# A change to a kernel

A Trainium2 kernel in raw Bass. Each change is traced through the code before it is run; then its result is given, and at the end why.

## The inputs

From the reference program:

~~~python
D_MODEL = 2048
BATCH = 1
SEQ = 512
DEPTH = 1
CHUNK = 64
Q_BLOCK = 128
N_HEADS = 16
Q_LORA = 512
KV_LORA = 512
QK_NOPE = 128
QK_ROPE = 64
V_HEAD = 128
MLA_WIDTH = N_HEADS * V_HEAD
ROPE_THETA = 10000.0
LRU_WIDTH = D_MODEL
LRU_BLOCKS = 16
LRU_BLOCK_DIM = LRU_WIDTH // LRU_BLOCKS
CONV_K = 4
LRU_C = 8.0
PLE_DIM = 256
EPS = 1e-6
IN_SIZES = (Q_LORA, KV_LORA, QK_ROPE, MLA_WIDTH, LRU_WIDTH, LRU_WIDTH, D_MODEL, D_MODEL)
IN_TOTAL = sum(IN_SIZES)
IN_SPLITS = tuple(int(s) for s in np.cumsum(IN_SIZES)[:-1])
kernel_name = "hybrid_mla_rglru_gated_merge"
_drawn_inputs = setup_inputs
def setup_inputs(seed: int = 0) -> dict:
    key = jax.random.key(seed)
    ks = jax.random.split(key, 32)
    f32 = jnp.float32
    def nrm(k, shape, fan_in):
        return jax.random.normal(k, shape, f32) * (fan_in ** -0.5)
    def gain(k, shape):
        return 1.0 + 0.02 * jax.random.normal(k, shape, f32)
    x = jax.random.normal(ks[0], (BATCH, SEQ, D_MODEL), f32)
    p = jax.random.normal(ks[1], (DEPTH, BATCH, SEQ, PLE_DIM), f32)
    offset = jax.random.randint(ks[2], (BATCH, 1), 0, 4096, dtype=jnp.int32)
    positions = offset + jnp.arange(SEQ, dtype=jnp.int32)[None, :]
    u = jax.random.uniform(ks[3], (DEPTH, LRU_WIDTH), f32, 0.9, 0.999)
    a0 = u ** (1.0 / LRU_C)
    lru_lambda = jnp.log(a0) - jnp.log1p(-a0)
    return {
        "x": x,
        "p": p,
        "positions": positions,
        "attn_norm": gain(ks[4], (DEPTH, D_MODEL)),
        "w_in": nrm(ks[5], (DEPTH, D_MODEL, IN_TOTAL), D_MODEL),
        "q_a_norm": gain(ks[6], (DEPTH, Q_LORA)),
        "w_q_b": nrm(ks[7], (DEPTH, Q_LORA, N_HEADS * (QK_NOPE + QK_ROPE)), Q_LORA),
        "kv_a_norm": gain(ks[8], (DEPTH, KV_LORA)),
        "w_kv_b": nrm(ks[9], (DEPTH, KV_LORA, N_HEADS * (QK_NOPE + V_HEAD)), KV_LORA),
        "conv_w": nrm(ks[10], (DEPTH, CONV_K, LRU_WIDTH), CONV_K),
        "conv_b": 0.01 * jax.random.normal(ks[11], (DEPTH, LRU_WIDTH), f32),
        "w_rg": nrm(ks[12], (DEPTH, LRU_BLOCKS, LRU_BLOCK_DIM, LRU_BLOCK_DIM), LRU_BLOCK_DIM),
        "b_rg": 0.01 * jax.random.normal(ks[13], (DEPTH, LRU_WIDTH), f32),
        "w_ig": nrm(ks[14], (DEPTH, LRU_BLOCKS, LRU_BLOCK_DIM, LRU_BLOCK_DIM), LRU_BLOCK_DIM),
        "b_ig": 0.01 * jax.random.normal(ks[15], (DEPTH, LRU_WIDTH), f32),
        "lru_lambda": lru_lambda,
        "w_o_mla": nrm(ks[16], (DEPTH, MLA_WIDTH, D_MODEL), MLA_WIDTH),
        "w_o_lru": nrm(ks[17], (DEPTH, LRU_WIDTH, D_MODEL), LRU_WIDTH),
        "w_out": nrm(ks[18], (DEPTH, D_MODEL, D_MODEL), D_MODEL),
        "ple_norm": gain(ks[19], (DEPTH, D_MODEL)),
        "w_ple_gate": nrm(ks[20], (DEPTH, D_MODEL, D_MODEL), D_MODEL),
        "w_ple": nrm(ks[21], (DEPTH, PLE_DIM, D_MODEL), PLE_DIM),
        "final_norm": gain(ks[22], (D_MODEL,)),
    }
def setup_inputs(seed=0):
    import zlib
    import numpy as np
    out = dict(_drawn_inputs(seed))
    spreads = {}
    factors = {'attn_norm': 8.0,
     'q_a_norm': 8.0,
     'kv_a_norm': 8.0,
     'conv_b': 15.438,
     'b_rg': 64.0,
     'b_ig': 64.0,
     'ple_norm': 64.0,
     'final_norm': 7.988,
     'p': 3.193,
     'w_ple_gate': 4.781,
     'w_ple': 3.193}
    for name, (base, spread) in spreads.items():
        noise = np.random.default_rng([zlib.crc32(name.encode()), seed]).standard_normal(out[name].shape)
        drawn = base * np.exp(spread * noise) if base else spread * noise
        out[name] = __import__('jax').numpy.asarray(drawn.astype(out[name].dtype))
    for name, factor in factors.items():
        out[name] = (out[name] * factor).astype(out[name].dtype)
    return out
~~~

## The kernel

This version passes the check below. Parts that the changes do not touch are left out, as marked.

~~~python
from contextlib import ExitStack
import numpy as np
import concourse.bass as bass
from concourse import mybir
F32 = mybir.dt.float32
F32R = mybir.dt.float32r
I32 = mybir.dt.int32
ALU = mybir.AluOpType
ACT = mybir.ActivationFunctionType
AX_X = mybir.AxisListType.X
P = 128
EPS = 1e-6
# ... lines 13 to 15 left out
QK_ROPE = 64
# ... lines 17 to 19 left out
class Chain:
    def __init__(self, eng, sem):
        self.eng, self.sem, self.n = eng, sem, 0
        self.i, self.stride, self.start = 0, 0, 0
    def __call__(self, ins, wait=True):
# ... lines 25 to 28 left out
    def enter(self, i, stride):
        self.i, self.stride, self.start = i, stride, self.n
    def leave(self, trips):
        assert self.n - self.start == self.stride, f"a body has {self.n - self.start} steps"
        self.n = self.start + self.stride * trips
        self.i, self.stride = 0, 0
def trunk_layer(nc, x, p, positions, vectors, conv_w, w_in, w_q_b, w_kv_b, w_rg, w_ig, w_o_mla, w_o_lru,
                w_out, w_ple_gate, w_ple, final_norm, rope_const, out):
    S, D = x.shape
    PLE = p.shape[1]
    LORA = w_q_b.shape[0]
    HEADS = w_q_b.shape[1] // (QK_NOPE + QK_ROPE)
    TT = S // P
    KD = D // P
    KL = LORA // P
    KP = PLE // P
    W = 512
    NG = D // W
    RING = 4
    RAWC = 4
    SCALE = 1.0 / float(np.sqrt(QK_NOPE + QK_ROPE))
    assert S == W and TT == 4 and KD == 16 and KL == 4 and HEADS == 16 and NG == 4 and KP == 2
    COL_Q, COL_KV, COL_KR = 0, LORA, 2 * LORA
    COL_GMLA = COL_KR + QK_ROPE
    COL_U = COL_GMLA + D
    COL_GLRU = COL_U + D
    COL_M = COL_GLRU + D
# ... lines 56 to 63 stand in the diff
    C_Y = C_ATT + NG * 3 * KL
    C_O = C_Y + 2 * NG * KD
    C_E = C_O + NG * KD
# ... lines 67 to 81 stand in the diff
    V_QA, V_KVA = 6 * KD, 6 * KD + KL
    N1 = 6 * KD + 2 * KL
    V_CW = N1
# ... lines 85 to 91 stand in the diff
        def sb(name, shape, dt=F32):
            return ctx.enter_context(nc.sbuf_tensor(name, shape, dt))
        def sem(name):
            return ctx.enter_context(nc.semaphore(name))
        def lay(*tensors):
            with ExitStack() as place:
                return [place.enter_context(nc.sbuf_tensor(n, s, d)) for n, s, d in tensors]
        sb("line_pad", [P, 96])
        with ExitStack() as place:
            wblock = [place.enter_context(nc.sbuf_tensor(f"wblock{n}", [P, 4, 2 * P], F32)) for n in range(3)]
            tw1 = place.enter_context(nc.sbuf_tensor("tw1", [P, 4, 2, P], F32))
            cut2 = place.enter_context(nc.sbuf_tensor("cut2", [P, 2, 7, 2, P], F32R))
# ... lines 104 to 106 left out
        stage = sb("stage", [P, 4, W])
# ... lines 108 to 111 left out
        vec = sb("vec", [P, N1 + N2])
        sp8 = sb("sp8", [P, KD])
        nsp8 = sb("nsp8", [P, KD])
        spt = sb("spt", [P, 4, KD])
# ... lines 116 to 122 left out
        R1, R2 = 2 * KD * S, 2 * KD * S
        hhi, hlo, xraw, sqj, praw, vrow, pthi, ptlo = lay(
# ... lines 125 to 128 left out
        _, shi, slo, cut0, cut1, tw0, _ = lay(
            ("seven_r1", [P, R1], F32),
            ("shi", [P, 4, KD // 2, H], F32R), ("slo", [P, 4, KD // 2, H], F32R),
# ... lines 132 to 143 stand in the diff
            ("kvhi", [P, KL, S], F32R), ("kvlo", [P, KL, S], F32R),
            ("cosT", [P, S], F32), ("sinT", [P, S], F32),
            ("latq", [P, KL, S], F32), ("latkv", [P, KL, S], F32), ("tsw", [P, S], F32), ("krz", [P, S], F32),
# ... lines 147 to 151 left out
        (qnhi, qnlo, knhi, knlo, vhi, vlo, prob, pjhi, pjlo, _, _, qrf, qr) = lay(
            ("qnhi", [P, 4, S], F32R), ("qnlo", [P, 4, S], F32R),
            ("knhi", [P, 4, S], F32R), ("knlo", [P, 4, S], F32R),
            ("vhi", [P, TT, W], F32R), ("vlo", [P, TT, W], F32R),
            ("prob", [P, 10 * P], F32), ("pjhi", [P, 10 * P], F32R), ("pjlo", [P, 10 * P], F32R),
            ("att_pad", [P, R1 - 24 * S - 30 * P], F32), ("att_r2", [P, R2], F32),
# ... lines 158 to 164 left out
        _, plep, gfin = lay(("ple_r1", [P, R1], F32), ("plep", [P, NG, TT, W], F32), ("gfin", [P, D], F32))
        ps = ctx.enter_context(nc.psum_tensor("ps", [P, 8, 512], F32))
# ... lines 167 to 169 left out
        out_ready = [sem(f"out_ready{n}") for n in range(TT)]
        block_landed = [sem(f"block_landed{n}") for n in range(3)]
        x_landed = [sem(f"x_landed{n}") for n in range(TT)]
        released = [sem("released0"), sem("released1")]
# ... lines 174 to 184 stand in the diff
         qr_lo, s_done, nb_ready, exp_done, p_ready, t_done, pj_hi, pj_lo, pv_done, o_out, o_split,
         l_split, sig_landed, y_out, m_split, xr_landed, x1_ready, x1t_done, x1_hi, x1_lo, ple_landed,
# ... lines 187 to 197 left out
        X_SET = (0, 1, 0, 1)
        cuts, tws = (cut0, cut1, cut2), (tw0, tw1)
# ... lines 200 to 209 stand in the diff
            return i * (i + 1) // 2 * P
        TURN = {0: (0, 0, 0), 1: (1, 0, 4 * P), 3: (1, 3 * P, 7 * P), 2: (2, 0, 8 * P)}
# ... lines 212 to 222 left out
        def _(sp):
# ... lines 224 to 239 left out
            def two_groups(c0, i, sources):
                for g, (w, col) in enumerate(sources):
                    for j in range(4):
                        r = c0 // RAWC + 4 * g + j
                        slot_free(r, i, 8)
                        sp.dma_start(raw[:, r % 2], block_rows(w, col, j)).then_inc(raw_landed[r % 2], 16)
# ... lines 246 to 265 stand in the diff
            for n, (what, j) in enumerate((("m", 0), ("m", 1), ("qr", 0), ("m", 2), ("qr", 1), ("m", 3))):
                r = C_M3 // RAWC + n
# ... lines 268 to 296 left out
        def _(pool):
# ... lines 298 to 319 left out
        def _(act):
            step = Chain(act, act_step)
            def split(c, i=0, stride=0):
                if c >= C_END:
                    return
                if c % RAWC == 0:
                    act.wait_ge(raw_landed[c // RAWC % 2], landed(c, i, stride))
                if c >= RING:
                    act.wait_ge(chunk_used, i * stride + (c - RING + 1))
                act.activation(whi[:, c % RING], raw[:, c // RAWC % 2, c % RAWC], ACT.Copy).then_inc(hi_ready, 1)
# ... lines 330 to 355 left out
            def x_turned(n):
                for k in range(4 * n, 4 * n + 4):
                    act.wait_ge(turned, 3 + k)
                    act.activation(hhi[:, k], ps[:, 4 * X_SET[n] + k % 4], ACT.Copy,
                                   scale=vec[:, V_ATTN + k:V_ATTN + k + 1]).then_inc(h_hi, 1)
# ... lines 361 to 392 left out
            for g in range(2):
                for k in range(KD):
# ... lines 395 to 397 left out
                    if n >= 0 and n % 2 == 0 and n < 16:
                        at = (slice(None), n // 4, slice(4 * (n // 2 % 2), 4 * (n // 2 % 2) + 4))
                        act.wait_ge(s_whole, n // 2 + 1)
                        act.activation(shi[at], swhole[at], ACT.Copy).then_inc(s_hi, 1)
                if g == 0:
                    merge_gate(0)
            def copy_first(u):
# ... lines 405 to 435 stand in the diff
                    for c in range(C_LRU, C_LRU + RING):
                        split(c)
                if n >= 6 and n % 4 == 2:
                    copy_first(n // 4 - 1)
                if n < BATCHES:
                    act.wait_ge(sums_ready, n + 1)
                    act.activation(cut[:, 0, T1:], tws[n % 2][:], ACT.Copy).then_inc(cut_thi, 1)
                if n >= 7 and n % 4 == 3:
# ... lines 444 to 512 stand in the diff
            def latent_hi(src, dst, n):
                for m in range(KL):
                    act.wait_ge(lat_ready, n + m + 1)
                    act.activation(dst[:, m], src[:, m], ACT.Copy).then_inc(lat_hi, 1)
            def swap_quadrants(src, dst, n):
                for quad in range(4):
                    f, o = 32 * quad, 32 * (quad ^ 1)
                    act.dma_start(dst[o:o + 32], src[f:f + 32]).then_inc(swapped[n], 16)
# ... lines 521 to 525 left out
            def squares(lat, n):
                if n == 0:
                    act.wait_ge(sig_stored, 16)
                for m in range(KL):
                    act.wait_ge(lat_raw, n + m + 1)
                    act.activation(stage[:, m], lat[:, m], ACT.Square).then_inc(lat_square, 1)
            def merge_gate_out(n, s, used, stored):
                for m in range(4):
                    ins = act.activation(stage[:, m], ps[:, 4 * s + m], ACT.Sigmoid)
                ins.then_inc(released[s], 1)
                act.wait_ge(released[s], used + 1)
# ... lines 537 to 579 stand in the diff
                    latent_hi(latkv, kvhi, KL)
# ... lines 581 to 590 left out
            def projection_hi(g, part, ms):
                for m in ms:
                    act.activation((qnhi, knhi, vhi)[part][:, m], ps[:, 4 * ((part + g + 1) % 2) + m], ACT.Copy,
                                   scale=1.0 if part else SCALE).then_inc(proj_hi, 1)
# ... lines 595 to 750 left out
        def _(dve):
            step = Chain(dve, dve_step)
            def signal(s, n=1):
                dve.sem_inc(s, n)
# ... lines 755 to 807 left out
            def sum_piece(f, p):
# ... lines 809 to 812 left out
                first, second = (two, two) if f == 0 else (one, two)
# ... lines 814 to 842 left out
            def sum_step(n, k):
                if n >= BATCHES:
# ... lines 845 to 851 stand in the diff
                        dve.wait_ge(cut_lo, n - 1)
                    dve.tensor_tensor(tw[:, 0:2], w[:, 0:3:2], w[:, 3:4].broadcast_to([P, 2, 2, P]), ALU.add).then_inc(sum_part, 1)
                elif k == 1:
                    dve.wait_ge(sum_part, 2 * n + 1)
                    dve.tensor_tensor(tw[:, 2], tw[:, 1], w[:, 0], ALU.add).then_inc(sum_part, 1)
                else:
                    dve.wait_ge(sum_part, 2 * n + 2)
                    dve.tensor_tensor(tw[:, 3], tw[:, 2], w[:, 1], ALU.add).then_inc(sums_ready, 1)
# ... lines 860 to 866 stand in the diff
                else:
                    dve.wait_ge(cut_thi, n + 1)
                    lo_of(cut[:, 1, T1:], tws[n % 2][:], cut[:, 0, T1:]).then_inc(cut_lo, 1)
            def combine(n, k):
# ... lines 871 to 883 left out
                elif k == 2:
                    dve.wait_ge(z_part, 3 * u + 2)
                    dve.tensor_tensor(z[:, 3:7:3], q[:, 4:5].broadcast_to([P, 2, H]), z[:, 4:6], ALU.subtract).then_inc(z_part, 1)
                else:
                    dve.wait_ge(z_part, 3 * u + 3)
# ... lines 889 to 895 stand in the diff
                sum_step(n, 0)
# ... lines 897 to 918 left out
            step(dve.scalar_tensor_tensor(spt[:, 0], spt[:, 3], 2.0, spt[:, 0], ALU.mult, ALU.add))
            step(dve.tensor_scalar(sp8[:], spt[:, 0], LRU_C, None, ALU.mult))
# ... lines 921 to 968 stand in the diff
            TURN2 = float(np.round((2 * np.pi - TURN1) * 2.0 ** 22) / 2.0 ** 22)
# ... lines 970 to 974 left out
            step(dve.tensor_scalar(tmp[:, 2], tmp[:, 2], -MAGIC, None, ALU.add))
            for part in (TURN1, TURN2, TURN3):
# ... lines 977 to 998 stand in the diff
            def normalised(lat, gain, asked, lo, hi, n):
                step(dve.reciprocal(tmp[:, 1], tmp[:, 0]))
# ... lines 1001 to 1009 left out
            def rotate(tiles, swapped_tiles, n):
# ... lines 1011 to 1013 left out
                for tile in tiles:
                    step(dve.tensor_tensor(tile, tile, cosT[:], ALU.mult), wait=False)
                for other in swapped_tiles:
# ... lines 1017 to 1023 stand in the diff
            step(dve.tensor_tensor(tmp[:, 4], krz[:], tsw[:], ALU.add))
            signal(kr_summed)
            rotate([tmp[:, 4]], [tsw[:]], 0)
            signal(kr_ready)
            dve.wait_ge(kr_hi, 1)
            for e in range(2):
                dve.memset(krlo[e][head_rows(1 - e)].bitcast(F32), 0.0).then_inc(kr_zero, 1)
# ... lines 1031 to 1037 stand in the diff
            rotate([qrf[:, t] for t in range(4)], [latq[:, t] for t in range(4)], 1)
            signal(rotated)
# ... lines 1040 to 1220 left out
        def _(pe):
# ... lines 1222 to 1239 left out
            def claim(s, n, i=0, per=0):
                if n:
                    pe.wait_ge(released[s], i * per + n)
            def chunk(c, what, s, ahi, alo, k, kn, i=0, stride=0):
                pe.wait_ge(lo_ready, i * stride + (c + 1))
                what(s, c % RING, ahi, alo, k == 0, k == kn - 1).then_inc(chunk_used, 1)
# ... lines 1246 to 1293 left out
            for n in range(BATCHES):
# ... lines 1295 to 1298 left out
                pe.wait_ge(cut_lo_part, n + 1)
                pe.wait_ge(cut_lo, n + 1)
                for e in range(2):
# ... lines 1302 to 1350 stand in the diff
                    for j in range(KD):
                        mm(ps[:, 1], krw2[:, j], hhi[:, j], j == 0, False)
# ... lines 1353 to 1356 left out
            for n in range(KD + 2 * KL):
                c = C_M3 + n
                j = [j for j in range(2) if C_QR[j] <= c < C_QR[j] + KL]
                if j:
                    kq = c - C_QR[j[0]]
                    if kq == 0:
                        pe.wait_ge(lat_lo, KL)
                        claim(1, U_QR + j[0])
                    chunk(c, features, 1, qlhi[:, kq], qllo[:, kq], kq, KL)
# ... lines 1366 to 1372 stand in the diff
            def ahead(g, k, m):
# ... lines 1374 to 1575 left out
~~~

## The check

Each version is built for the chip and then run in the instruction-level simulator with its race detector on. The run must end, and the outputs must be finite and agree with the reference within bounds. A version can fail by a data race, a semaphore race, a deadlock, NaN or inf, wrong values, a read of memory that it has not written, or a refusal by the build. The simulator fills memory that was never written with NaN and refuses most reads of bytes that still belong to an earlier tile. The race detector takes semaphore waits and drains, with what follows from them, as order. Queue order serves between TensorE's matmuls and transposes, except in the row-tile case below; on another engine it does not order a compute instruction's write after an earlier compute instruction's read, whatever the distance. It also counts as data races, when nothing orders them, two engines on one PSUM bank and 32-partition quadrant, reads included; two matmuls from different row tiles of one tiling mode into one bank and quadrant; and two Pool instructions in which different Q7 cores both read or both write the same 16 partitions, the cores being counted from each operand's start partition. A wait on an engine's compute instruction covers its earlier compute instructions. Most reads of SBUF or PSUM bytes last written under another tensor's name are refused, padding included.

## Change 1, to the kernel above

~~~diff
--- before.py
+++ after.py
@@ -56,8 +56,9 @@
     C_PLE = 0
     C_M = C_PLE + NG * KP
     C_LRU = C_M + 2 * KD
-    C_M2 = C_LRU + 2 * NG * KD
-    C_LAT = C_M2 + KD
+    C_M2 = C_LRU + 2 * KD
+    C_LAT = C_M2 + 3 * KD
+    C_U = (C_LRU, C_LRU + KD, C_M2 + KD, C_M2 + 2 * KD)
     C_M3 = C_LAT + 2 * KD
     C_QR = (C_M3 + 2 * RAWC, C_M3 + 4 * RAWC)
     C_ATT = C_M3 + KD + 2 * KL
@@ -67,15 +68,16 @@
     C_END = C_E + NG * KD
     U_M = (5, 4)
     U_SEVEN = (6, 5)
-    U_LRU = (14, 13)
-    U_M2 = 25
-    U_LAT = (18, 26)
-    U_M3 = 20
-    U_QR = 28
-    U_ATT = (21, 30)
-    U_Y = (31, 40)
-    U_O = (35, 44)
-    UNITS, BATCHES = 4 * NG, 16 * NG
+    U_LRU = (17, 18, 21, 21)
+    SET_U = (1, 0, 0, 1)
+    U_M2 = 20
+    U_LAT = (24, 24)
+    U_M3 = 26
+    U_QR = 26
+    U_ATT = (27, 28)
+    U_Y = (37, 38)
+    U_O = (41, 42)
+    SIGS, UNITS, BATCHES = 2 * NG, 6 * NG, 24 * NG
     H = S // 2
     LAG = 4
     V_ATTN, V_PLE, V_CB, V_BRG, V_BIG, V_LAM = (KD * n for n in range(6))
@@ -85,7 +87,7 @@
     N2 = 4 * KD
     ple_scr = nc.dram_tensor("ple_scr", [NG, P, TT, W], F32).ap()
     sig_scr = nc.dram_tensor("sig_scr", [2 * NG, P, 4, S], F32).ap()
-    gate_scr = nc.dram_tensor("gate_scr", [NG, P, 4, S], F32).ap()
+    gate_scr = nc.dram_tensor("gate_scr", [2 * NG, P, 4, S], F32).ap()
     lru_scr = nc.dram_tensor("lru_scr", [NG, P, 4, S], F32).ap()
     o_scr = nc.dram_tensor("o_scr", [NG, P, 4, S], F32).ap()
     with ExitStack() as ctx:
@@ -132,12 +134,15 @@
             ("cut0", [P, 2, 7, 2, P], F32R), ("cut1", [P, 2, 7, 2, P], F32R), ("tw0", [P, 4, 2, P], F32),
             ("seven_pad", [P, 8], F32))
         _, swhole, _ = lay(("seven_r12", [P, R1 + R2], F32), ("swhole", [P, 4, KD // 2, H], F32), ("whole_pad", [P, 8], F32))
-        _, upad, _, xc, xchi, xclo, rr, ii, gg, sqa, _, graw, gwhi, gwlo = lay(
-            ("lru_r1", [P, R1], F32),
+        _, gg, upad, _, xc, xchi, xclo, rr, ii, _, graw, gwhi, gwlo = lay(
+            ("lru_r1", [P, R1], F32), ("gg", [P, 4, S], F32),
             ("upad", [P, 4, S + 3], F32), ("upad_pad", [P, P - 16], F32), ("xc", [P, 4, S], F32), ("xchi", [P, 4, S], F32R),
             ("xclo", [P, 4, S], F32R), ("rr", [P, 4, S], F32), ("ii", [P, 4, S], F32),
-            ("gg", [P, 4, S], F32), ("sqa", [P, S], F32), ("lru_pad", [P, R2 - 4 * S - P - 25 * S], F32),
+            ("lru_pad", [P, R2 - 4 * S - P - 24 * S], F32),
             ("graw", [P, KD, 2 * P], F32), ("gwhi", [P, 4, 2 * P], F32R), ("gwlo", [P, 4, 2 * P], F32R))
+        _, _, _, _, _, asq = lay(
+            ("sq_r1", [P, R1], F32), ("sq_gg", [P, 4, S], F32), ("sq_upad", [P, 4, S + 3], F32),
+            ("sq_pad", [P, P - 16], F32), ("sq_xc", [P, 4, S], F32), ("asq", [P, 4, S], F32))
         (_, qlhi, qllo, kvhi, kvlo, cosT, sinT, latq, latkv, tsw, krz, tmp, krw, krw2, posi, _, krhi, krlo0, krlo1) = lay(
             ("lat_r1", [P, R1], F32),
             ("qlhi", [P, KL, S], F32R), ("qllo", [P, KL, S], F32R),
@@ -174,11 +179,11 @@
         (hi_ready, lo_ready, chunk_used, dve_step, act_step, consts_ready, p_landed, vec_landed, turned,
          pt_hi, pt_lo, vec_ready, stage_stored, sumsq_ready, root_asked, root_ready, xs_ready, h_hi,
          h_lo, sp_exp_asked, sp_exp_ready, sp_ready, gsig_ready, graw_landed, gw_hi, gw_lo, gates_done, xc_ready,
-         xc_hi, xc_lo, ri_ready, decay_ready, var_ready, mult_ready, lgate_ready, lru_ready) = map(sem, (
+         xc_hi, xc_lo, ri_ready, decay_ready, var_ready, mult_ready, lgate_landed, lru_ready, tanh_ready, exp_ready) = map(sem, (
             "hi_ready lo_ready chunk_used dve_step act_step consts_ready p_landed vec_landed turned "
             "pt_hi pt_lo vec_ready stage_stored sumsq_ready root_asked root_ready xs_ready h_hi "
             "h_lo sp_exp_asked sp_exp_ready sp_ready gsig_ready graw_landed gw_hi gw_lo gates_done xc_ready "
-            "xc_hi xc_lo ri_ready decay_ready var_ready mult_ready lgate_ready lru_ready").split())
+            "xc_hi xc_lo ri_ready decay_ready var_ready mult_ready lgate_landed lru_ready tanh_ready exp_ready").split())
         (krw_landed, krw_hi, krw_lo, pos_landed, angle_ready, sin_ready, sq_ready, sum_done, kr_done,
          lat_ready, lat_hi, lat_lo, x_rstd, kr_ready, kr_hi, kr_lo, kr_zero, v_done, sig_stored, stage_idle, s_whole, s_hi, s_lo, cut_whi, sums_ready, cut_thi, cut_lo, cut_lo_part, sum_part, z_part, z_first, cut_used,
          z_ready, z_gate, z_done, z_stored, gate_landed, proj_hi, qr_hi,
@@ -200,10 +205,16 @@
         z = stage[:].rearrange("q m (e n) -> q (m e) n", e=2)
         W11, W21, W22, T1, T3, T2, T4 = range(7)
         PRODUCTS = (W11, W21, T2, T3, T1, T4, W22)
+        def place(n):
+            return n % 3 if n < BATCHES - 1 else 0
+        def fetched(n):
+            return 64 * (n // 3 + 1) if n < BATCHES - 1 else 64 * (BATCHES // 3 + 1)
+        def holder(n):
+            return n - 3 if n < BATCHES - 1 else n - 2
         def quarters(n):
-            return wblock[n % 3][:].rearrange("q f (k n) -> q f k n", k=2)
+            return wblock[place(n)][:].rearrange("q f (k n) -> q f k n", k=2)
         def unit_group(u):
-            return (sig_scr, u // 2 + 2) if u < UNITS // 2 else (gate_scr, u // 2 - NG)
+            return (sig_scr, u // 2 + 2) if u < SIGS else (gate_scr, (u - SIGS) // 2)
         def ple_stage(g):
             return stage[:] if g == 0 else sqj[:, g - 1].rearrange("q (m n) -> q m n", n=W)
         def score_at(i):
@@ -246,20 +257,20 @@
             two_groups(C_M, 0, ((w_in, COL_M), (w_in, COL_M + W)))
             for n in range(BATCHES):
                 u, j = n // 4, n % 4
-                col = COL_M + 2 * W + 2 * P * u if u < UNITS // 2 else COL_GMLA + 2 * P * (u - UNITS // 2)
+                col = (COL_M + 2 * W, COL_GMLA, COL_GLRU)[u // SIGS] + 2 * P * (u % SIGS)
                 if n < 3:
                     sp.wait_ge(lo_ready, C_LRU - RAWC if n < 2 else C_LRU)
                 else:
-                    sp.wait_ge(cut_lo, n - 2)
-                    sp.wait_ge(cut_lo_part, n - 2)
+                    sp.wait_ge(cut_lo, holder(n) + 1)
+                    sp.wait_ge(cut_lo_part, holder(n) + 1)
                 for slot, (e, f) in enumerate(((0, 0), (1, 0), (1, 1), (0, 1))):
                     sp.dma_start(quarters(n)[:, slot], w_in[4 * j * P:4 * (j + 1) * P, col + f * P:col + (f + 1) * P].rearrange(
-                        "(k e q) n -> q e k n", q=P, e=2)[:, e]).then_inc(block_landed[n % 3], 16)
+                        "(k e q) n -> q e k n", q=P, e=2)[:, e]).then_inc(block_landed[place(n)], 16)
             sp.wait_ge(cut_lo, BATCHES)
-            with sp.Fori(0, NG) as i:
-                two_groups(C_LRU, i, ((w_in, i * W + COL_U), (w_in, i * W + COL_GLRU)))
             m2 = COL_M + 2 * (NG - 1) * W
-            two_groups(C_M2, 0, ((w_in, m2), (w_in, COL_Q)))
+            two_groups(C_LRU, 0, ((w_in, COL_U), (w_in, COL_U + W)))
+            two_groups(C_M2, 0, ((w_in, m2), (w_in, COL_U + 2 * W)))
+            two_groups(C_M2 + 2 * KD, 0, ((w_in, COL_U + 3 * W), (w_in, COL_Q)))
             two_groups(C_LAT + KD, 0, ((w_in, COL_KV),))
             wq = w_q_b.rearrange("(k q) (h d) -> q k h d", q=P, h=HEADS)
             wkv = w_kv_b.rearrange("(k q) (h d) -> q k h d", q=P, h=HEADS)
@@ -405,31 +416,31 @@
                 act.wait_ge(cut_used, 4 * (u + 1))
                 if u == 0:
                     act.wait_ge(stage_stored, 16 * (NG + 2))
-                if u > UNITS // 2:
-                    act.wait_ge(z_done, u - UNITS // 2)
+                if u > SIGS:
+                    act.wait_ge(z_done, u - SIGS)
                 act.activation(z[:, 7], ps[:, 4 * ((u + 1) % 2), 0:H], ACT.Copy).then_inc(z_first, 1)
             def sigmoid_unit(u):
                 act.wait_ge(z_ready, u + 1)
                 act.sem_inc(released[(u + 1) % 2], 1)
-                gate = u >= UNITS // 2
+                gate = u >= SIGS
                 act.activation(z[:, 4:8] if gate else z[:, 0:4], z[:, 0:4], ACT.Sigmoid).then_inc(z_gate, 1)
             def store_unit(u):
-                if u >= UNITS // 2:
-                    act.wait_ge(z_done, u - UNITS // 2 + 1)
+                if u >= SIGS:
+                    act.wait_ge(z_done, u - SIGS + 1)
                 else:
                     act.wait_ge(z_gate, u + 1)
                 scr, g = unit_group(u)
                 act.dma_start(scr[g][:, 2 * (u % 2):2 * (u % 2) + 2], stage[:, 0:2]).then_inc(z_stored, 16)
             for n in range(BATCHES + 5):
                 if n < BATCHES:
-                    cut = cuts[n % 3]
+                    cut = cuts[place(n)]
                     if n == 0:
                         act.wait_ge(s_lo, 16)
                     if n == 2:
                         merge_gate(1)
                     if n >= 3:
-                        act.wait_ge(cut_used, n - 2)
-                    act.wait_ge(block_landed[n % 3], 64 * (n // 3 + 1))
+                        act.wait_ge(cut_used, holder(n) + 1)
+                    act.wait_ge(block_landed[place(n)], fetched(n))
                     act.activation(cut[:, 0, W11:T1], quarters(n)[:, 0:3], ACT.Copy).then_inc(cut_whi, 1)
                 if n == BATCHES:
                     act.wait_ge(cut_used, BATCHES - 1)
@@ -444,69 +455,88 @@
                     sigmoid_unit(n // 4 - 1)
                 if n >= 8 and n % 4 == 0:
                     store_unit(n // 4 - 2)
-            act.wait_ge(cut_used, BATCHES)
-            for j, w in enumerate((w_rg, w_ig)):
-                act.dma_start(graw[:, :, j * P:(j + 1) * P], w.rearrange("h i j -> i h j")).then_inc(graw_landed, 16)
-            act.wait_ge(sp_exp_asked, 1)
-            act.activation(spt[:, 1], spt[:, 0], ACT.Exp, scale=-1.0).then_inc(sp_exp_ready, 1)
-            act.wait_ge(z_stored, 16 * UNITS)
-            def lru_finish(k, i):
-                if k == 0:
-                    act.wait_ge(ri_ready, i * 8 + 8)
-                    for t in range(4):
-                        act.activation(upad[:, t, 3:], rr[:, t], ACT.Tanh,
-                                       scale=sp8[:, bass.ds(i * 4 + t, 1)]).then_inc(decay_ready, 1)
+            def gate_weights(i):
+                if i == 0:
+                    act.wait_ge(graw_landed, 32)
+                else:
+                    act.wait_ge(gates_done, 4 * i)
+                act.activation(gwhi[:], graw[:, 4 * i:4 * i + 4], ACT.Copy).then_inc(gw_hi, 1)
+            def lru_x(i, t):
+                act.wait_ge(xc_ready, 4 * i + t + 1)
+                act.activation(xchi[:, t], xc[:, t], ACT.Copy).then_inc(xc_hi, 1)
+            def lru_sigmoids(i, pair):
+                for t in (2 * pair, 2 * pair + 1):
+                    b = 4 * SET_U[i] + 2 * (t % 2)
+                    act.wait_ge(gates_done, 4 * i + t + 1)
+                    act.activation(rr[:, t], ps[:, b], ACT.Sigmoid, bias=vec[:, V_BRG + 4 * i + t:V_BRG + 4 * i + t + 1]).then_inc(ri_ready, 1)
+                    act.activation(ii[:, t], ps[:, b + 1], ACT.Sigmoid, bias=vec[:, V_BIG + 4 * i + t:V_BIG + 4 * i + t + 1]).then_inc(ri_ready, 1)
+                act.wait_ge(ri_ready, 8 * i + 4 * pair + 4)
+                act.sem_inc(released[SET_U[i]], 1)
+            def lru_tanh(i, pair):
+                if i == 0 and pair == 0:
+                    act.wait_ge(sp_ready, 1)
+                for t in (2 * pair, 2 * pair + 1):
+                    act.activation(upad[:, t, 3:], rr[:, t], ACT.Tanh, scale=sp8[:, 4 * i + t:4 * i + t + 1]).then_inc(tanh_ready, 1)
+            def lru_decay(i):
+                act.wait_ge(tanh_ready, 4 * i + 4)
+                for t in range(4):
+                    act.activation(rr[:, t], rr[:, t], ACT.Exp, scale=nsp8[:, 4 * i + t:4 * i + t + 1]).then_inc(exp_ready, 1)
+            def lru_decay_square(i):
+                for t in range(4):
+                    act.wait_ge(exp_ready, 4 * i + t + 1)
+                    act.activation(asq[:, t], rr[:, t], ACT.Square).then_inc(decay_ready, 1)
+            def lru_root(i):
+                for t in range(4):
+                    act.wait_ge(var_ready, 4 * i + t + 1)
+                    act.activation(upad[:, t, 3:], upad[:, t, 3:], ACT.Sqrt).then_inc(mult_ready, 1)
+            def lru_gate_in(i):
+                act.wait_ge(z_stored, 16 * (2 * SIGS + 2 * i + 2))
+                if i == 0:
+                    act.wait_ge(cut_used, BATCHES)
+                else:
+                    act.wait_ge(stage_stored, 16 * (NG + 2 + i))
+                act.dma_start(gg[:], gate_scr[NG + i]).then_inc(lgate_landed, 16)
+            def lru_out(i):
+                act.wait_ge(lru_ready, i + 1)
+                act.dma_start(lru_scr[i], gg[:]).then_inc(stage_stored, 16)
+            def lru_work(i, k, d):
+                if k == 2 + d:
+                    lru_x(i, 0)
+                if k == 3 + d:
+                    lru_x(i, 1)
+                if k == 5 + d:
+                    lru_x(i, 2)
+                if k == 6 + d:
+                    lru_x(i, 3)
+                    lru_sigmoids(i, 0)
+                if k == 7 + d:
+                    lru_tanh(i, 0)
+                    lru_gate_in(i)
+                if k == 8 + d:
+                    lru_sigmoids(i, 1)
+                    lru_tanh(i, 1)
+                if k == 9 + d:
+                    lru_decay(i)
+                if k == 10 + d:
+                    lru_decay_square(i)
+                if k == 11 + d:
+                    lru_root(i)
+            for k in range(KD):
+                split(C_U[0] + RING + k)
                 if k == 1:
-                    act.wait_ge(decay_ready, i * 8 + 4)
-                    for t in range(4):
-                        act.activation(rr[:, t], rr[:, t], ACT.Exp,
-                                       scale=nsp8[:, bass.ds(i * 4 + t, 1)]).then_inc(decay_ready, 1)
+                    act.wait_ge(cut_used, BATCHES)
+                    for j, w in enumerate((w_rg, w_ig)):
+                        act.dma_start(graw[:, :, j * P:(j + 1) * P], w.rearrange("h i j -> i h j")).then_inc(graw_landed, 16)
                 if k == 4:
-                    for t in range(4):
-                        act.wait_ge(var_ready, i * 4 + (t + 1))
-                        act.activation(upad[:, t, 3:], upad[:, t, 3:], ACT.Sqrt).then_inc(mult_ready, 1)
-                if k == 6:
-                    act.wait_ge(stage_stored, i * 16 + 16 * (NG + 2))
-                    for m in range(4):
-                        act.activation(gg[:, m], ps[:, m], ACT.Sigmoid).then_inc(lgate_ready, 1)
-                if k == 12:
-                    act.wait_ge(lru_ready, i + 1)
-                    act.dma_start(lru_scr[bass.ds(i, 1)].rearrange("a q m n -> q (a m) n"), gg[:]).then_inc(stage_stored, 16)
-            def lru_input(i, n):
-                for k in range(KD):
-                    split(C_LRU + n * 2 * KD + RING + k, i, 2 * KD)
-                    if n:
-                        lru_finish(k, i)
-                    if k == 8:
-                        act.activation(gwhi[:], graw[:, bass.ds(i * 4 + 4 * n, 4)], ACT.Copy).then_inc(gw_hi, 1)
-            def lru_gates(i, n):
-                for k in range(KD):
-                    split(C_LRU + n * 2 * KD + RING + KD + k, i, 2 * KD)
-                    if k in (2, 4, 6, 7):
-                        t = (2, 4, 6, 7).index(k)
-                        act.wait_ge(xc_ready, i * 4 + (4 * n + t + 1))
-                        act.activation(xchi[:, t], xc[:, t], ACT.Copy).then_inc(xc_hi, 1)
-                    if k in (8, 9, 11, 12):
-                        t = (8, 9, 11, 12).index(k)
-                        b = 4 + 2 * (t % 2)
-                        act.wait_ge(gates_done, i * 4 + (4 * n + t + 1))
-                        act.activation(rr[:, t], ps[:, b], ACT.Sigmoid,
-                                       bias=vec[:, bass.ds(i * 4 + (V_BRG + 4 * n + t), 1)]).then_inc(ri_ready, 1)
-                        act.activation(ii[:, t], ps[:, b + 1], ACT.Sigmoid,
-                                       bias=vec[:, bass.ds(i * 4 + (V_BIG + 4 * n + t), 1)]).then_inc(ri_ready, 1)
-                        if t % 2:
-                            act.wait_ge(ri_ready, i * 8 + (8 * n + 2 * t + 2))
-                            act.sem_inc(released[1], 1)
-            act.wait_ge(graw_landed, 32)
-            act.wait_ge(sp_ready, 1)
-            lru_input(0, 0)
-            lru_gates(0, 0)
-            with act.Fori(0, NG - 1) as i:
-                lru_input(i, 1)
-                lru_gates(i, 1)
-            act.wait_ge(gates_done, 4 * NG)
-            act.dma_start(krw[:], w_in[:, COL_KR:COL_KR + QK_ROPE].rearrange("(k q) n -> q k n", q=P)).then_inc(krw_landed, 16)
-            act.dma_start(posi[:], positions.partition_broadcast(P)).then_inc(pos_landed, 16)
+                    act.wait_ge(sp_exp_asked, 1)
+                    act.activation(spt[:, 1], spt[:, 0], ACT.Exp, scale=-1.0).then_inc(sp_exp_ready, 1)
+                if k == 14:
+                    gate_weights(0)
+            for k in range(KD):
+                split(C_U[1] + RING + k)
+                lru_work(0, k, 0)
+                if k == 14:
+                    gate_weights(1)
             def root(n):
                 act.wait_ge(root_asked, n)
                 act.activation(tmp[:, 2], tmp[:, 1], ACT.Sqrt).then_inc(root_ready, 1)
@@ -537,43 +567,65 @@
                 act.dma_start(sig_scr[2 * (NG - 1) + n], stage[:]).then_inc(stored, 16)
             for k in range(KD):
                 split(C_M2 + RING + k)
-                lru_finish(k, NG - 1)
+                if k == 3:
+                    lru_out(0)
+                lru_work(1, k, 4)
+            act.wait_ge(z_stored, 16 * UNITS)
             merge_gate_out(0, 1, U_M2, sig_stored)
             for k in range(KD):
+                split(C_U[2] + RING + k)
+                if k == 8:
+                    lru_out(1)
+                if k == 10:
+                    gate_weights(2)
+            for k in range(KD):
+                split(C_U[3] + RING + k)
+                lru_work(2, k, 0)
+                if k == 14:
+                    gate_weights(3)
+            for k in range(KD):
                 split(C_LAT + RING + k)
-                if k == 14:
+                if k == 3:
+                    lru_out(2)
+                lru_work(3, k, 4)
+                if k == 13:
+                    act.dma_start(krw[:], w_in[:, COL_KR:COL_KR + QK_ROPE].rearrange("(k q) n -> q k n", q=P)).then_inc(krw_landed, 16)
+                    act.dma_start(posi[:], positions.partition_broadcast(P)).then_inc(pos_landed, 16)
+            for k in range(KD):
+                split(C_LAT + RING + KD + k)
+                if k == 6:
                     act.wait_ge(krw_landed, 16)
                     act.activation(krw2[:, :, 0:QK_ROPE], krw[:], ACT.Copy).then_inc(krw_hi, 1)
-            for k in range(KD):
-                split(C_LAT + RING + KD + k)
-                if k == 0:
+                if k == 8:
+                    lru_out(3)
+                    squares(latq, 0)
+                if k == 10:
                     act.wait_ge(angle_ready, 1)
                     act.activation(tmp[:, 1], tmp[:, 0], ACT.Sin).then_inc(sin_ready, 1)
                     act.activation(tmp[:, 2], tmp[:, 0], ACT.Sin, scale=0.5).then_inc(sin_ready, 1)
-                if k == 1:
-                    squares(latq, 0)
-                if k == 6:
+                if k == 12:
                     root(TT + 1)
-                if k == 7:
+                if k == 13:
+                    act.wait_ge(stage_stored, 16 * (2 * NG + 2))
                     latent_hi(latq, qlhi, 0)
-                if k == 8:
+                if k == 14:
                     act.wait_ge(kr_done, 1)
                     step(act.activation(krz[:], ps[:, 1], ACT.Copy))
                     act.sem_inc(released[0], 1)
                     for e in range(2):
                         act.dma_start(tsw[head_rows(1 - e)], krz[head_rows(e)]).then_inc(halves_swapped, 16)
-                if k == 10:
-                    act.wait_ge(kr_summed, 1)
-                    swap_quadrants(tmp[:, 4], tsw, 0)
-                if k == 13:
-                    act.wait_ge(kr_ready, 1)
-                    act.activation(krhi[:], tmp[:, 4], ACT.Copy).then_inc(kr_hi, 1)
             for n in range(KD + 2 * KL):
                 c = C_M3 + n
                 split(c + RING)
                 if n == 0:
+                    act.wait_ge(kr_summed, 1)
+                    swap_quadrants(tmp[:, 4], tsw, 0)
+                if n == 1:
                     act.wait_ge(sum_done, 1)
                     squares(latkv, KL)
+                if n == 4:
+                    act.wait_ge(kr_ready, 1)
+                    act.activation(krhi[:], tmp[:, 4], ACT.Copy).then_inc(kr_hi, 1)
                 if n == 7:
                     root(TT + 2)
                 if n == 9:
@@ -845,7 +897,7 @@
                     return
                 tw, w = tws[n % 2], quarters(n)
                 if k == 0:
-                    dve.wait_ge(block_landed[n % 3], 64 * (n // 3 + 1))
+                    dve.wait_ge(block_landed[place(n)], fetched(n))
                     if n == 1:
                         dve.wait_ge(lo_ready, C_LRU)
                     if n >= 2:
@@ -860,7 +912,7 @@
             def low_step(n, k):
                 if not 0 <= n < BATCHES:
                     return
-                cut = cuts[n % 3]
+                cut = cuts[place(n)]
                 if k == 0:
                     dve.wait_ge(cut_whi, n + 1)
                     lo_of(cut[:, 1, W11:T1], quarters(n)[:, 0:3], cut[:, 0, W11:T1]).then_inc(cut_lo_part, 1)
@@ -889,7 +941,7 @@
                     dve.tensor_tensor(z[:, 1:3], z[:, 4:7:2], q[:, 5:7], ALU.add).then_inc(z_ready, 1)
             def gate(n):
                 u = n // 4 - 2
-                if n % 4 == 0 and u >= UNITS // 2:
+                if n % 4 == 0 and u >= SIGS:
                     dve.wait_ge(z_gate, u + 1)
                     dve.tensor_tensor(z[:, 0:4], z[:, 0:4], z[:, 4:8], ALU.mult).then_inc(z_done, 1)
             for n in range(BATCHES + 5):
@@ -921,48 +973,55 @@
             step(dve.tensor_scalar(nsp8[:], spt[:, 0], -LRU_C, None, ALU.mult))
             signal(sp_ready)
             step(dve.memset(upad[:, :, 0:3], 0.0))
-            with dve.Fori(0, NG) as i:
-                step.enter(i, 49)
-                dve.wait_ge(chunk_used, i * (2 * KD) + (C_LRU + KD))
+            for i in range(NG):
+                s = SET_U[i]
+                dve.wait_ge(chunk_used, C_U[i] + KD)
                 for m in range(4):
-                    step(dve.tensor_copy(upad[:, m, 3:], ps[:, 4 + m]), wait=m == 3)
-                signal(released[1])
+                    step(dve.tensor_copy(upad[:, m, 3:], ps[:, 4 * s + m]), wait=m == 3)
+                signal(released[s])
                 for m in range(4):
                     def tap(n):
-                        return vec[:, bass.ds(i * 4 + (V_CW + n * KD + m), 1)]
-                    step(dve.tensor_scalar(xc[:, m], upad[:, m, 0:S], tap(0), vec[:, bass.ds(i * 4 + (V_CB + m), 1)],
+                        return vec[:, V_CW + n * KD + 4 * i + m:V_CW + n * KD + 4 * i + m + 1]
+                    step(dve.tensor_scalar(xc[:, m], upad[:, m, 0:S], tap(0), vec[:, V_CB + 4 * i + m:V_CB + 4 * i + m + 1],
                                            ALU.mult, ALU.add))
                     for n in range(1, 4):
                         step(dve.scalar_tensor_tensor(xc[:, m], upad[:, m, n:n + S], tap(n), xc[:, m], ALU.mult, ALU.add))
                     signal(xc_ready)
                     if m == 1:
                         dve.wait_ge(gw_hi, i + 1)
-                        step(dve.tensor_tensor(gwlo[:], graw[:, bass.ds(i * 4, 4)], gwhi[:].bitcast(F32), ALU.subtract))
+                        step(dve.tensor_tensor(gwlo[:], graw[:, 4 * i:4 * i + 4], gwhi[:].bitcast(F32), ALU.subtract))
                         signal(gw_lo)
                     if m % 2:
                         for t in (m - 1, m):
-                            dve.wait_ge(xc_hi, i * 4 + (t + 1))
+                            dve.wait_ge(xc_hi, 4 * i + t + 1)
                             lo_of(xclo[:, t], xc[:, t], xchi[:, t]).then_inc(xc_lo, 1)
-                for t in range(4):
-                    dve.wait_ge(decay_ready, i * 8 + (t + 5))
-                    step(dve.tensor_tensor(sqa[:], rr[:, t], rr[:, t], ALU.mult))
-                    step(dve.scalar_tensor_tensor(upad[:, t, 3:], sqa[:], 1.0, upad[:, t, 3:], ALU.add, ALU.mult))
-                    signal(var_ready)
+                dve.wait_ge(ri_ready, 8 * i + 8)
                 for t in range(4):
                     step(dve.tensor_tensor(ii[:, t], ii[:, t], xc[:, t], ALU.mult), wait=t == 3)
                 for t in range(4):
-                    dve.wait_ge(mult_ready, i * 4 + (t + 1))
+                    dve.wait_ge(decay_ready, 4 * i + t + 1)
+                    dve.scalar_tensor_tensor(upad[:, t, 3:], asq[:, t], 1.0, upad[:, t, 3:], ALU.add,
+                                             ALU.mult).then_inc(var_ready, 1)
+                for t in range(4):
+                    dve.wait_ge(mult_ready, 4 * i + t + 1)
                     step(dve.tensor_tensor(ii[:, t], ii[:, t], upad[:, t, 3:], ALU.mult))
                     step(dve.tensor_tensor_scan(xc[:, t], rr[:, t], ii[:, t], 0.0, ALU.mult, ALU.add))
-                for m in range(4):
-                    dve.wait_ge(lgate_ready, i * 4 + (m + 1))
-                    step(dve.tensor_tensor(gg[:, m], ps[:, m], gg[:, m], ALU.mult), wait=m == 3)
-                signal(released[0])
-                for m in range(4):
-                    step(dve.tensor_tensor(gg[:, m], gg[:, m], xc[:, m], ALU.mult), wait=m == 3)
+                    if t == 0:
+                        dve.wait_ge(lgate_landed, 16 * (i + 1))
+                    step(dve.tensor_tensor(gg[:, t], gg[:, t], xc[:, t], ALU.mult), wait=t == 3)
                 signal(lru_ready)
-            step.leave(NG)
-            dve.wait_ge(stage_stored, 16 * (2 * NG + 2))
+            def latent_copy(c, bank0, lat, n):
+                dve.wait_ge(chunk_used, c)
+                for m in range(KL):
+                    dve.tensor_copy(lat[:, m], ps[:, bank0 + m]).then_inc(lat_raw, 1)
+                dve.wait_ge(lat_raw, n + KL)
+                signal(released[bank0 // 4])
+            def latent_sum(n):
+                for m in range(1, KL):
+                    dve.wait_ge(lat_square, n + m + 1)
+                    step(dve.tensor_tensor(stage[:, 0], stage[:, 0], stage[:, m], ALU.add))
+                signal(sq_ready)
+            latent_copy(C_LAT + KD, 0, latq, 0)
             dve.wait_ge(pos_landed, 16)
             MAGIC = 1.5 * 2.0 ** 23
             TURN1 = 6.28125
@@ -977,22 +1036,13 @@
                 step(dve.scalar_tensor_tensor(tmp[:, 1], tmp[:, 2], -part, tmp[:, 1], ALU.mult, ALU.add))
             step(dve.tensor_scalar(tmp[:, 0], tmp[:, 1], HALF, -HALF, ALU.min, ALU.max))
             signal(angle_ready)
+            latent_sum(0)
             dve.wait_ge(krw_hi, 1)
             lo_of(krw2[:, :, QK_ROPE:], krw[:], krw2[:, :, 0:QK_ROPE]).then_inc(krw_lo, 1)
             dve.wait_ge(sin_ready, 2)
             step(dve.tensor_tensor(cosT[:], tmp[:, 2], tmp[:, 2], ALU.mult))
             step(dve.tensor_scalar(cosT[:], cosT[:], -2.0, 1.0, ALU.mult, ALU.add))
             step(dve.tensor_scalar(sinT[:], tmp[:, 1], ropec[:, 2:3], None, ALU.mult))
-            def latent(c, bank0, lat, n):
-                dve.wait_ge(chunk_used, c)
-                for m in range(KL):
-                    dve.tensor_copy(lat[:, m], ps[:, bank0 + m]).then_inc(lat_raw, 1)
-                dve.wait_ge(lat_raw, n + KL)
-                signal(released[bank0 // 4])
-                for m in range(1, KL):
-                    dve.wait_ge(lat_square, n + m + 1)
-                    step(dve.tensor_tensor(stage[:, 0], stage[:, 0], stage[:, m], ALU.add))
-                signal(sq_ready)
             def variance(bank, n):
                 dve.wait_ge(sum_done, n)
                 step(dve.tensor_scalar(tmp[:, 0], ps[:, bank], 1.0 / LORA, EPS, ALU.mult, ALU.add))
@@ -1017,7 +1067,6 @@
                     step(dve.tensor_tensor(other, other, sinT[:], ALU.mult), wait=other is swapped_tiles[-1])
                 for tile, other in zip(tiles, swapped_tiles):
                     step(dve.tensor_tensor(tile, tile, other, ALU.add), wait=tile is tiles[-1])
-            latent(C_LAT + KD, 0, latq, 0)
             variance(0, 1)
             normalised(latq, V_QA, TT + 1, qllo, qlhi, 0)
             dve.wait_ge(halves_swapped, 32)
@@ -1031,7 +1080,8 @@
             for e in range(2):
                 rows = head_rows(e)
                 lo_of(krlo[e][rows], tmp[rows, 4], krhi[rows]).then_inc(kr_lo, 1)
-            latent(C_LAT + 2 * KD, 4, latkv, KL)
+            latent_copy(C_LAT + 2 * KD, 4, latkv, KL)
+            latent_sum(KL)
             variance(4, 2)
             signal(released[1])
             normalised(latkv, V_KVA, TT + 2, kvlo, kvhi, KL)
@@ -1302,49 +1352,47 @@
                     k = 2 * j + e
                     for i, what in enumerate(PRODUCTS):
                         o = ps[:, 4 * s + i // 2, i % 2 * H:(i % 2 + 1) * H]
-                        h, l = cuts[n % 3][:, 0, what, e], cuts[n % 3][:, 1, what, e]
+                        h, l = cuts[place(n)][:, 0, what, e], cuts[place(n)][:, 1, what, e]
                         ahi, alo = moving(i, k)
                         last = k == KD // 2 - 1
                         pe.matmul(o, h, ahi, start=k == 0 and i % 2 == 0, stop=False, skip_group_check=True)
                         pe.matmul(o, h, alo, start=False, stop=False, skip_group_check=True)
                         ins = pe.matmul(o, l, ahi, start=False, stop=last, skip_group_check=True)
                 ins.then_inc(cut_used, 1)
-            with pe.Fori(0, NG) as i:
-                def gates(t):
-                    pe.wait_ge(xc_lo, i * 4 + (t + 1))
+            def gates(i, pair):
+                s = SET_U[i]
+                if pair == 0:
+                    pe.wait_ge(gw_lo, i + 1)
+                claim(s, U_LRU[i] + 1 + pair)
+                for t in (2 * pair, 2 * pair + 1):
+                    pe.wait_ge(xc_lo, 4 * i + t + 1)
                     for j in range(2):
-                        o = ps[:, 4 + 2 * (t % 2) + j]
+                        o = ps[:, 4 * s + 2 * (t % 2) + j]
                         h, l = gwhi[:, t, j * P:(j + 1) * P], gwlo[:, t, j * P:(j + 1) * P]
                         mm(o, h, xchi[:, t], True, False)
                         mm(o, h, xclo[:, t], False, False)
                         ins = mm(o, l, xchi[:, t], False, True)
                     ins.then_inc(gates_done, 1)
-                claim(1, U_LRU[1], i, 3)
+            def whole_group(c0, s, used, finishing=None, d=0):
+                claim(s, used)
                 for k in range(KD):
-                    chunk(C_LRU + k, features, 1, hhi[:, k], hlo[:, k], k, KD, i, 2 * KD)
-                claim(0, U_LRU[0], i, 1)
-                for k in range(KD):
-                    chunk(C_LRU + KD + k, features, 0, hhi[:, k], hlo[:, k], k, KD, i, 2 * KD)
-                    if k in (7, 10):
-                        first = 0 if k == 7 else 2
-                        pe.wait_ge(gw_lo, i + 1)
-                        claim(1, U_LRU[1] + (1 if k == 7 else 2), i, 3)
-                        gates(first)
-                        gates(first + 1)
+                    chunk(c0 + k, features, s, hhi[:, k], hlo[:, k], k, KD)
+                    if finishing is not None and k in (5 + d, 8 + d):
+                        gates(finishing, (k - 5 - d) // 3)
+            whole_group(C_U[0], SET_U[0], U_LRU[0])
+            whole_group(C_U[1], SET_U[1], U_LRU[1], 0, 0)
+            whole_group(C_M2, 1, U_M2, 1, 4)
+            whole_group(C_U[2], SET_U[2], U_LRU[2])
+            whole_group(C_U[3], SET_U[3], U_LRU[3], 2, 0)
+            whole_group(C_LAT, 0, U_LAT[0], 3, 4)
             def square_sum(bank, n):
                 pe.wait_ge(sq_ready, n)
                 ins = mm(ps[:, bank], ones[:], stage[:, 0], True, True)
                 ins.then_inc(sum_done, 1)
-            claim(1, U_M2)
-            for k in range(KD):
-                chunk(C_M2 + k, features, 1, hhi[:, k], hlo[:, k], k, KD)
-            claim(0, U_LAT[0])
-            for k in range(KD):
-                chunk(C_LAT + k, features, 0, hhi[:, k], hlo[:, k], k, KD)
             claim(1, U_LAT[1])
             for k in range(KD):
                 chunk(C_LAT + KD + k, features, 1, hhi[:, k], hlo[:, k], k, KD)
-                if k == 6:
+                if k == 12:
                     claim(0, U_LAT[0] + 1)
                     square_sum(0, 1)
                     pe.wait_ge(krw_lo, 1)
@@ -1366,7 +1414,7 @@
                 else:
                     chunk(c, features, 0, hhi[:, k], hlo[:, k], k, KD)
                     k += 1
-                if n == 5:
+                if n == 6:
                     claim(1, U_LAT[1] + 1)
                     square_sum(4, 2)
             use = list(U_ATT)
~~~

### Trace

1. Hunks in order.
 - Constants: C_M2, C_LAT and a new tuple C_U; U_* claim counts; SET_U; SIGS 8, UNITS 24, BATCHES 96.
 - gate_scr doubles to 8 groups.
 - Layout: gg moves to the front of R2, sqa goes, asq is a new alias.
 - Semaphores: lgate_ready out; lgate_landed, tanh_ready, exp_ready in.
 - place/fetched/holder replace n % 3; unit_group changes.
 - SP: column choice, waits, flat chunk order.
 - ACT: SIGS in the Strassen units, a new LRU pipeline, moved krw/pos loads and latent steps.
 - DVE: flat LRU loop, latent split into copy and sum.
 - PE: flat groups, gates moved, square_sum positions.

2. Chunk numbering. KD=16, NG=4, KP=2: C_PLE=0, C_M=8, C_LRU=40, C_M2=72, C_LAT=120, C_U=(40,56,88,104), C_M3=152. Before: C_M2=40+128=168, C_LAT=184, C_M3=216. SP issues U0,U1 at 40; m2,U2 at 72; U3,Q at 104; KV at 136, which equals C_LAT+16. PE order is U0(40), U1(56), M2(72), U2(88), U3(104), LAT(120), KV(136), C_M3(152). Contiguous on both sides.

3. ACT splits run RING=4 ahead: the Strassen loop splits 40..43, then C_U[0]+4+k covers 44..59, C_U[1] 60..75, C_M2 76..91, C_U[2] 92..107, C_U[3] 108..123, C_LAT 124..139, second half 140..155, and C_M3 continues with c+4=156. No gap.

4. Does DVE produce the low parts for the flat range? lo_ready is waited by PE, and its producer is in left-out lines, possibly on Pool (lines 298 to 319). The printed DVE loop never raised lo_ready in the old Fori, so the producer is elsewhere, and a Pool loop would have to cover any C_LRU trips. Those lines are unseen. The old Fori with `split(c, i, stride)` shows that a chunk loop there could use constants C_LRU and C_M2; this line is not printed and no guess is made.

5. Strassen placement. BATCHES=96; place(95)=0, place(94)=94%3=1, place(93)=0. Batch 95 reuses block 0 after 93: holder(95)=93, and SP waits cut_lo 94. block_landed0 receives n=0,3,...,93, i.e. 32 loads of 64, so fetched(93)=64*32=2048 and fetched(95)=64*(32+1)=2112. Agreement. ACT waits cut_used holder+1=94 at n=95, and PE releases 94 without needing batch 95. tws[n%2] stays alternate: 95 uses tw1, 93 used tw1, guarded by cut_lo.
 Does ACT at iteration 95 stall anything DVE needs for 93 or 94? Their cut_whi were issued at 93 and 94 and the cut_thi at the same iterations. Batch 93's low steps finish, then SP loads 95. DVE `sum_step(95)` waits on the load of 95, which needs cut_lo 94, meaning batch 93's final low step. DVE iteration n handles sum_step(n), with low_step for an earlier index; if sum_step(95, 0) came before low_step(93) finished, a cycle would form. At n=95 the lagging low index is presumably 94 (ACT's cut_thi for n comes with sums_ready n+1 in the same trip). For the ordinary ring, the load of n needs cut_lo n-2, which is batch n-3.

6. That last point needs care. In the loop, `sum_step(n, 0)` stands first in each trip, before combine, low_step and gate of the trip. If low steps run for n-1 in trip n, batch 93's final low step is in trip 94, before sum_step(95,0). ACT's `cut_hi` for 94 does not depend on 95. cut_lo-wait inside sum_step is `dve.wait_ge(cut_lo, n - 1)` for n>=2, i.e. batch n-2's final low step already complete: at n=95 it demands cut_lo 94, batch 93. This wait in the passing order precedes the low step of the trip on the same queue, so batch n-2 is finished before trip n. The cycle is excluded by that order on DVE's queue, which `dve.wait_ge(cut_lo, n - 1)` in the passing version implies.

7. Why place the last block in 0? cut2 is laid under wblock/tw1 outside the LRU region; cut0/cut1/tw0 sit in R2. graw is loaded at k==1 after `act.wait_ge(cut_used, BATCHES)`. Batch 95 in cut0, 94 in cut1, and cut2's last is batch 92. The ring of raw may overlap wblock or cut2: ACT's splits of C_LRU..C_LRU+3 at n==BATCHES wait `cut_used, BATCHES - 1`=95, so batches up to 94 are done on PE, and SP's raw loads wait `cut_lo, BATCHES`. Batch 95 is then only in cut0, which lies in R2. If whi overlays cut2 and wblock the old code with 64 batches had place(63)=0 by 63%3; the new function restores that property, since 95%3=2. Consistent.

8. Units. u runs 0..23; groups: u<8 sig_scr[u//2+2] gives 2..5; u 8..23 gives gate_scr[0..7]. Columns: index u//8 picks M+2W, GMLA, GLRU with 256*(u%8). Four groups of 512 per source. Unit set: ACT releases `released[(u + 1) % 2]`, 12 for each set instead of 8.

9. Claims. Before: U_LRU=(14,13) after 16 units; each set gained 8. Now 12 each: set 0 base 18, set 1 base 17. Releases thereafter, set 1: U0 claims 17; copy gives 18; set 0: U1 claims 18, copy gives 19. gates(0,0) on set 1 claim U_LRU[0]+1=18; sigmoids give 19; pair 1 claims 19, gives 20. M2 on set 1 claims U_M2=20; merge_gate_out releases one: 21. gates(1,·) on set 0 claim 19 and 20, giving 21. U2 on set 0 claims 21, copy 22. U3 on set 1 claims 21, copy 22. gates(2) on set 0 claim 22, 23, giving 24. LAT on set 0 claims 24. gates(3) on set 1 claim 22, 23, giving 24. KV on set 1 claims 24. All agree.
 Later: latent_copy(0) gives set 0 25; claim(0, U_LAT[0]+1)=25; the krz release gives 26=U_M3. Set 1: KV copy 25; claim U_LAT[1]+1=25; DVE variance signal 26=U_QR[0]. Before, U_LAT[0]=18 led to U_M3=20 and U_LAT[1]=26 to U_QR=28; the same differences. U_ATT was (21,30) and is (27,28): +1 and +2 from U_M3 and U_QR, unchanged. U_Y 31→37, 40→38: differences 10 and 10, before 10 and 10. U_O +4 each.

10. merge_gate_out(0, 1, U_M2) waits `released[s], used + 1`=21: same pattern as before. Its sigmoids carry no printed wait before `ps`; merge_gate_out's head is printed whole. Does ACT wait for M2's matmuls? ACT has split C_M2+RING+15=91, which waits chunk_used >= 91-3=88, and 88 = C_M2+16. So all of M2 is done. That closes it through `act.wait_ge(chunk_used, ...)`.
 stage is written there: `act.wait_ge(z_stored, 16 * UNITS)` precedes it, and the store of unit 23 read stage. Good.

11. lru_work(1, k, 4) in M2: k=6 x0, 7 x1, 9 x2, 10 x3+sigmoids 0, 11 tanh and gate_in, 12 sigmoids 1, 13 decay, 14 square, 15 root. PE: gates(1,0) after chunk k=9, gates(1,1) after k=12. ACT at k=10 waits gates_done 5,6 having split C_M2+14, enough for chunk 81 = C_M2+9 (split at k=5). PE gates(1,0) needs xc_lo 6, DVE, which needs xc_hi from ACT k=6,7: earlier. Pair 1 needs released 20 from sigmoids pair 0 at k=10 and xc_hi 7,8 at k=9,10: no cycle. sigmoids(1) at k=12 waits gates after chunk C_M2+12, split at k=8. Fine.
 For d=0: x at 2,3,5,6; sigmoids pair 0 at 6; gates after chunk 5 (split at k=1). Pair 1 after chunk 8, split at k=4. ACT at k=6: split C_U[1]+10 needs chunk_used of C_U[1]+7, so PE must pass gates(0,0) (after chunk 5) and run chunks 6 and 7 first, before x3 is issued. gates(0,0) needs x0,x1 (k=2,3): available. At k=7: split needs chunk index 8 done; gates pair 1 comes after 8, fine. At k=8: the split C_U[1]+12 needs chunk C_U[1]+8 and then chunk_used C_U[1]+9.

12. Check that exactly: split(c) waits chunk_used c-3. At k=8, c=C_U1+12, wait C_U1+9, i.e. chunks 0..8 done, increments of the chunk itself precede gates. Holds. At k=7: chunks 0..7. At k=6: chunks 0..6. d=4 at k=12: chunks 0..12 done, gates pair 1 after chunk 12. Holds.

13. DVE against ACT. DVE i waits gw_hi i+1 at m==1: gate_weights(0) at U0 k=14, before the U1 loop; gate_weights(1) at U1 k=14, waits gates_done 4; DVE i=1 starts after C_U[1]+16. gate_weights(1) writes gwhi while gwlo is rewritten by DVE after gw_hi 2, itself after gates_done 4. Good. gate_weights(2) at U2 k=10 waits gates_done 8. OK.
 DVE i=0 is in order: after xc parts, ri_ready 8 (ACT k=8), decay_ready, mult_ready, lgate_landed; all by U1 k=11. DVE i=1's PSUM copy of set 0 frees only for gates(1). No ACT wait on i=1 precedes lru_out(0) at M2 k=3; x0 at k=6.

14. Buffers: upad[3:] written by tanh at k=7 (pair 0) while DVE's taps read it. tanh reads rr after ri_ready, from gates_done, from xc_lo of tiles, from DVE. Tile 0,1 taps are done before xc_lo 0,1; lru_tanh(·,0) touches tiles 0,1 only. Ordered. Pair 1 likewise. rr is overwritten by sigmoids(i+1): DVE's scan read of rr finishes before xc_ready of i+1, which precedes xc_hi. Ordered, steps waiting: scan steps have waits. ACT's own rr accesses: sigmoid→tanh via ri_ready; tanh read → exp write via tanh_ready 4; exp→square via exp_ready; Square reads rr, next sigmoid later via decay_ready through DVE.

15. asq alias: offsets gg 4S, upad 4S+12, pad P-16=112, xc 4S, then asq 4S: this is exactly where xchi lies (after xc). asq is fp32 at xchi's bytes. Square at k=10 writes after gates of that group finished reading xchi (gates_done through sigmoids 1). lo_of reads of xchi by DVE precede xc_lo. Next xchi write comes after xc_ready of i+1, after DVE read asq. Offset check: upad 4*515=2060, +112; both chains match.
 Reads of asq come under the name asq only. Reads of xchi are always after xchi rewrite. Good.

16. gg: moved to the start of R2, 2048 words. gate_in(0) at U1 k=7 waits cut_used 96; shi/slo/cut0 in R2 are dead. z_stored 16*(16+2i+2): units 16+2i,17+2i; store increments on one queue can mix, but z stores are serialized by stage reuse? Only with later stores outstanding could a count of 288 come from units 18,19. When gate_in(0) is reached, all 24 stores have been issued, and z_stored waits intermediate 288 of 384. 17. The question left by step 16 is whether 288 can mix units. All of them share the single `stage` area and `store_unit` runs in order; combine's wait on z_stored is in left-out lines. gg reuse: gate_in(1) waits stage_stored 16*7=112, which is 96 plus lru_out(0). Total 96+64=160 is what `16 * (2 * NG + 2)` asks before latent_hi writes qlhi over gg.

18. graw is reused by krw/posi at LAT k=13: ACT has passed sigmoids(3, 1), hence gates_done 16, hence gw_lo 4, so DVE's last graw read is over.

19. Tail, second half of LAT. ACT k=6 krw_hi, k=8 squares(latq), k=10 sines, k=12 root(5), k=13 latent_hi, k=14 krz and half swaps. DVE: latent_copy latq (lat_raw 4), angle, latent_sum, krw_lo, sin_ready, variance, normalised, halves_swapped, kr_summed. PE's square_sum after chunk 12 matches `root(TT + 1)` at k=12. No cycle here.

20. ACT in the C_M3 loop. n=0: waits kr_summed, issues swap_quadrants. n=1: sum_done 1, then `squares(latkv, KL)`, whose first wait is `act.wait_ge(lat_raw, n + m + 1)` = 5. n=4: waits kr_ready, then krhi with `.then_inc(kr_hi, 1)`. Who raises lat_raw to 5? Only `latent_copy`; the first call gives 4, and the second is `latent_copy(C_LAT + 2 * KD, 4, latkv, KL)`. On DVE that call stands after `signal(kr_ready)`, `dve.wait_ge(kr_hi, 1)`, the krlo memsets and the krlo subtractions.

21. So DVE stops at kr_hi 1 before copying latkv. ACT stops at n=1 for lat_raw 5, with the only kr_hi increment at n=4 behind it on the same queue. The cycle is ACT(n=1) → DVE latent_copy → DVE kr_hi wait → ACT(n=4). In the old order krhi came at k=13 of the preceding loop, before squares(latkv); the diff inverted them. The Trainium skill states that ScalarE and VectorE queues are strict FIFO, so neither can pass its wait.

22. Forecast: everything up to the kv latent appears ordered, with claims, placements and aliases agreeing. The moved krhi step is a certain circular wait on every schedule, met after LAT, and no printed earlier fault outranks it. The run should hang.

Verdict before the run: it deadlocks (chance of passing: 3 in 100).

### Result

The version deadlocked.

~~~text
DeadlockException: Deadlock detected!
simulate(): machine quiescent with 44 timeline(s) still parked — deadlock:
  core 0 I-1160: parked on SemWait { wait: SyncWait { sync_type: semaphore, id: 122, ant_name: Some("hi_ready"), wait_mode: sem_ge_reg, wait_value: None, wait_reg: Some("Pool_tmp_1157") }, receive_overhead_ns: 35 }
  core 0 I-13803: parked on SemWait { wait: SyncWait { sync_type: semaphore, id: 123, ant_name: Some("lo_ready"), wait_mode: sem_ge_imm, wait_value: Some(159), wait_reg: None }, receive_overhead_ns: 29 }
  core 0 I-2558: parked on SemWait { wait: SyncWait { sync_type: semaphore, id: 227, ant_name: Some("lat_raw"), wait_mode: sem_ge_imm, wait_value: Some(5), wait_reg: None }, receive_overhead_ns: 8 }
~~~

## Trying a fix

Steps 20 and 21 found this fault. I-2558, parked on `lat_raw` 5, is the first wait of `squares(latkv, KL)` at n == 1; `krhi` stands behind it at n == 4, while DVE needs `kr_hi` before the second `latent_copy`. The `lo_ready` 159 and `hi_ready` waits follow from ACT's halt.

~~~diff
--- before.py
+++ after.py
@@ -622,9 +622,8 @@
                     swap_quadrants(tmp[:, 4], tsw, 0)
                 if n == 1:
+                    act.wait_ge(kr_ready, 1)
+                    act.activation(krhi[:], tmp[:, 4], ACT.Copy).then_inc(kr_hi, 1)
                     act.wait_ge(sum_done, 1)
                     squares(latkv, KL)
-                if n == 4:
-                    act.wait_ge(kr_ready, 1)
-                    act.activation(krhi[:], tmp[:, 4], ACT.Copy).then_inc(kr_hi, 1)
                 if n == 7:
                     root(TT + 2)
~~~

`kr_ready` depends on the quadrant swap issued at n == 0 and on DVE work already fed, so ACT passes it and raises `kr_hi` before asking for `lat_raw` 5. DVE then copies `latkv`, and the squares reach `square_sum(4, 2)` after n == 6, ahead of `root(TT + 2)`. No count or space changes. The remaining risk is a fault in later or left-out lines that the halt hid, such as a race or a claim in the attention part. Chance of passing: 77 in 100.

The patched version passed the check.

The run confirms that raising `kr_hi` ahead of `squares(latkv, KL)` breaks the circle, and that no later fault trips the check; the patched version was not run on a chip. The patch cures the fault. It gives up the later slot of the `krhi` copy: the squares now also wait for `kr_ready`. Moving the second `latent_copy` ahead of DVE's `kr_hi` wait would likely serve too.

## Why change 1 failed

The rule is that an engine's wait holds back every increment behind it in its queue. It comes from the code's waits and from the strict FIFO order that step 21 takes from the Trainium skill. DVE's order of `kr_hi` wait and second copy is older than the change; only the place of the `krhi` copy protected it. On a chip the unpatched version would hang too, on semaphores that can never be met.

The trace in hindsight. Steps 20 and 21 decided it, with the right cycle and the value 5.

Step 11 is false in "At k=7: split needs chunk index 8 done": that split is `C_U[1]` + 11 and its wait is `C_U[1]` + 8, so chunks 0 to 7. Its k=6 claim that PE must "run chunks 6 and 7 first" is false too: the wait is `C_U[1]` + 7, chunks 0 to 6. Step 12 corrects both. Step 9 writes "U_QR[0]", but `U_QR = 26` is a plain integer. Step 6 writes "`cut_hi`", but the semaphore is `cut_whi`.

Step 7 is false in "cut0, which lies in R2", and step 16 repeats it. `shi` and `slo` take 16 * S words each, which is all of `R2`, so `cut0` begins just past it, under `graw`. The `graw` load waits for `cut_used` at `BATCHES`, so the order still holds.

Steps 4, 5, 6 and 17 rested on left-out lines: the chunk loop on Pool, the low-step order ("presumably 94" in step 5, used again in step 6), and the `z_stored` wait in `combine`. The patched version keeps all three parts unchanged and passes, so in the simulator they hold.

To carry over. When a step that raises a semaphore is moved later in one engine's queue, list the waits it now stands behind, and check that none needs work which another engine issues only after waiting for that same semaphore.
